# A change to a kernel

A Trainium2 kernel in Tile for eight cores. Each change is traced through the code before it is run; then its result is given, and at the end why.

## The inputs

From the reference program:

~~~python
D_MODEL = 2048
BATCH = 1
SEQ = 256
DEPTH = 2
RET_HEADS = 8
RET_QK_DIM = D_MODEL // 16
RET_V_DIM = 2 * RET_QK_DIM
RET_QK_WIDTH = RET_HEADS * RET_QK_DIM
RET_V_WIDTH = RET_HEADS * RET_V_DIM
RET_CHUNK = 128
RET_ROT_BASE = 10000.0
SWA_HEAD_DIM = 64
SWA_Q_HEADS = D_MODEL // SWA_HEAD_DIM
SWA_KV_HEADS = 8
SWA_Q_WIDTH = SWA_Q_HEADS * SWA_HEAD_DIM
SWA_KV_WIDTH = SWA_KV_HEADS * SWA_HEAD_DIM
SWA_WINDOW = 128
SWA_BLOCK = 128
IN_SPLITS = (RET_QK_WIDTH, RET_QK_WIDTH, RET_V_WIDTH, RET_V_WIDTH,
             SWA_Q_WIDTH, SWA_KV_WIDTH, SWA_KV_WIDTH, SWA_Q_WIDTH,
             D_MODEL, D_MODEL)
IN_WIDTH = sum(IN_SPLITS)
EPS = 1e-6
kernel_name = "hybrid_retention_swa_sink_adaln"
_drawn_inputs = setup_float32
def setup_float32(seed: int = 0) -> dict:
    key = jax.random.key(0)
    ks = jax.random.split(key, 14)
    d = D_MODEL
    f32 = jnp.float32
    nrm = lambda k, shape: jax.random.normal(k, shape, f32)
    return {
        "x": nrm(ks[0], (BATCH, SEQ, d)),
        "c": nrm(ks[1], (BATCH, d)),
        "norm_w": 1.0 + 0.02 * nrm(ks[2], (DEPTH, d)),
        "ada_w": nrm(ks[3], (DEPTH, d, 3 * d)) * (0.5 * d ** -0.5),
        "ada_b": 0.01 * nrm(ks[4], (DEPTH, 3 * d)),
        "w_in": nrm(ks[5], (DEPTH, d, IN_WIDTH)) * (d ** -0.5),
        "ret_gn_w": 1.0 + 0.02 * nrm(ks[6], (DEPTH, RET_V_WIDTH)),
        "attn_sinks": nrm(ks[7], (DEPTH, SWA_Q_HEADS)),
        "w_ret_o": nrm(ks[8], (DEPTH, RET_V_WIDTH, d)) * (RET_V_WIDTH ** -0.5),
        "w_swa_o": nrm(ks[9], (DEPTH, SWA_Q_WIDTH, d)) * (SWA_Q_WIDTH ** -0.5),
        "w_out": nrm(ks[10], (DEPTH, d, d)) * (d ** -0.5),
        "final_norm_w": 1.0 + 0.02 * nrm(ks[11], (d,)),
    }
def setup_float32(seed=0):
    import zlib
    import numpy as np
    out = dict(_drawn_inputs(seed))
    spreads = {}
    factors = {'norm_w': 8.0, 'ada_b': 7.167, 'ret_gn_w': 8.0, 'attn_sinks': 8.0, 'final_norm_w': 2.909}
    for name, (base, spread) in spreads.items():
        noise = np.random.default_rng([zlib.crc32(name.encode()), seed]).standard_normal(out[name].shape)
        drawn = base * np.exp(spread * noise) if base else spread * noise
        out[name] = __import__('jax').numpy.asarray(drawn.astype(out[name].dtype))
    for name, factor in factors.items():
        out[name] = (out[name] * factor).astype(out[name].dtype)
    return out
def setup_inputs():
    return {k: jnp.asarray(v).astype(jnp.bfloat16) for k, v in setup_float32(0).items()}
~~~

## The kernel

This version passes the check below. Parts that the changes do not touch are left out, as marked.

~~~python
import numpy as np
import ml_dtypes
import concourse.bass as bass
from concourse import mybir
from concourse.replica_groups import get_cc_xor_peer_info
BF = mybir.dt.bfloat16
HF = mybir.dt.float16
F32 = mybir.dt.float32
ALU = mybir.AluOpType
ACT = mybir.ActivationFunctionType
AX = mybir.AxisListType
D = 2048
EPS = 1e-6
WINDOW = 4
def input_shard_spec():
    return {}
def _tables():
    half = 64
    inv = 1.0 / (10000.0 ** np.linspace(0.0, 1.0, half, dtype=np.float32).astype(np.float64))
    pos = np.arange(256, dtype=np.float64)
    ang = inv[:, None] * pos[None, :]
    cos = np.concatenate([np.cos(ang), np.cos(ang)], 0).astype(np.float32)
# ... lines 23 to 37 left out
    ident = np.eye(128).astype(ml_dtypes.bfloat16)
    return rot, dec, mask, ident
def kernel(tc, ins, outs):
    nc = tc.nc
    PS = bass.MemoryType.PSUM
    groups = [list(range(8))]
    out = outs[0]
    if len(out.shape) == 3:
        out = out[0]
    x = ins["x"][0]
# ... lines 48 to 53 left out
    with (
        tc.tile_pool(name="wt", bufs=1) as wp,
        tc.tile_pool(name="cst", bufs=1) as cp,
        tc.tile_pool(name="xch", bufs=1) as xp_,
        tc.tile_pool(name="wk", bufs=2) as kp,
        tc.tile_pool(name="vp", bufs=1) as vp,
        tc.tile_pool(name="psP", bufs=3, space=PS) as psP,
        tc.tile_pool(name="psA", bufs=4, space=PS) as psA,
        tc.tile_pool(name="psM", bufs=1, space=PS) as psM,
    ):
        hist = []
        def load(dst, src):
            i = nc.sync.dma_start(out=dst, in_=src)
            if len(hist) >= WINDOW:
                tc.add_manual_dep(
                    i.ins, hist[-WINDOW].ins.name,
                    mybir.DependencyInfo(mybir.DependencyClass.Sync, mybir.DependencyReason.DATA),
                    reason="load window")
            hist.append(i)
        def load_cols(dst, mat, col0, width, kper=None):
            v = mat.rearrange("(k p) n -> p k n", p=128)
            if kper is None:
                kper = max(1, min(16, 1024 // width))
            for k0 in range(0, 16, kper):
                load(dst[:, k0:k0 + kper, :], v[:, k0:k0 + kper, bass.ds(sp * width + col0, width)])
        rows = cp.tile([64, 128], BF, name="rows")
        nc.vector.memset(rows[:], 0.0)
        vrow = cp.tile([32, 256], BF, name="vrow")
        nc.vector.memset(vrow[:], 0.0)
        xn = wp.tile([128, 2, 2048], BF, name="xn", tag="w_swa_o")
        xv = x.rearrange("(h p) d -> p h d", p=128)
        ident = cp.tile([128, 128], BF, name="ident")
# ... lines 86 to 89 left out
        warm = cp.tile([128, 1], F32, name="warm")
# ... lines 91 to 96 left out
        xo = cp.tile([128, 2, 256], BF, name="xo")
        NW, GN, AB, FN = 6, 8, 0, 10
        sink_b = cp.tile([128, 2, 4], BF, name="sink_b")
        def vec_rows(r0, vec2d):
            nc.sync.dma_start(out=vrow[r0:r0 + vec2d.shape[0], :], in_=vec2d[:, bass.ds(sp * 256, 256)])
        ada = ins["ada_w"]
        ada_t = {}
        def load_ada(l, part):
            t = wp.tile([128, 16, 256], BF, name="ada", tag="ada%d" % (part % 2))
            load_cols(t, ada[l], part * D, 256)
            ada_t[l, part] = t
        WA, WG, WM, WO, WS, WX = {}, {}, {}, {}, {}, {}
        def load_A(l):
            w = ins["w_in"][l]
            t = wp.tile([128, 16, 896], BF, name="wA")
            load_cols(t[:, :, 256:512], w, 6144, 256)
            v = w.rearrange("(k p) n -> p k n", p=128)
            for k0 in range(0, 16, 4):
                load(t[:, k0:k0 + 4, 0:256], v[:, k0:k0 + 4, bass.ds(sp * 128 + par * 896, 256)])
            load_cols(t[:, :, 512:576], w, 8192, 64)
            load_cols(t[:, :, 576:640], w, 8704, 64)
            load_cols(t[:, :, 640:896], w, 2048, 256)
            WA[l] = t
        def load_G(l):
            w = ins["w_in"][l]
            t = wp.tile([128, 16, 512], BF, name="wG")
            load_cols(t[:, :, 0:256], w, 4096, 256)
            load_cols(t[:, :, 256:512], w, 9216, 256)
            WG[l] = t
        def load_M(l):
            w = ins["w_in"][l]
            t = wp.tile([128, 16, 512], BF, name="wM")
            load_cols(t[:, :, 0:256], w, 11264, 256)
            load_cols(t[:, :, 256:512], w, 13312, 256)
            WM[l] = t
        def load_O(l):
            for dct, nm in ((WO, "w_ret_o"), (WS, "w_swa_o")):
                t = wp.tile([128, 16, 256], BF, name=nm)
                load_cols(t, ins[nm][l], 0, 256)
                dct[l] = t
        def load_X(l):
            t = wp.tile([128, 16, 256], BF, name="wX")
            load_cols(t, ins["w_out"][l], 0, 256)
            WX[l] = t
        SH, SC, GT = 0, 1, 2
# ... lines 142 to 147 left out
        rot = cp.tile([128, 512], F32, name="rot")
# ... lines 149 to 153 left out
        dec = cp.tile([128, 2, 128], F32, name="dec")
        nc.sync.dma_start(out=dec[:], in_=dec_d[bass.ds(sp * 128, 128), :].rearrange("p (a n) -> p a n", a=2))
        pe_po = cp.tile([128, 2], F32, name="pe_po")
        nc.sync.dma_start(out=pe_po[:], in_=par_d[bass.ds(sp, 1), :].broadcast_to([128, 2]))
        mask = cp.tile([128, 256], BF, name="mask")
        nc.sync.dma_start(out=mask[:], in_=mask_d[:, :])
        load_G(0)
        t0 = wp.tile([128, 16, 256], F32, name="t0", tag="wM")
        u0 = vp.tile([128, 16, 256], HF, name="u0", tag="v")
        junk = wp.tile([128, 4, 1024], BF, name="junk", tag="wX")
# ... lines 164 to 176 left out
        ident_f = cp.tile([128, 128], F32, name="ident_f")
        nc.vector.tensor_copy(ident_f[:], ident[:])
        ident_h = cp.tile([128, 128], HF, name="ident_h")
        nc.vector.tensor_copy(ident_h[:], ident[:])
        ones_f = cp.tile([128, 128], F32, name="ones_f")
        nc.vector.memset(ones_f[:], 1.0)
        half_f = cp.tile([128, 1], F32, name="half_f")
        nc.vector.memset(half_f[:], 0.5)
        nhalf = cp.tile([128, 1], F32, name="nhalf")
        nc.vector.memset(nhalf[:], -0.5)
        ones_b = cp.tile([128, 1], HF, name="ones_b")
        nc.vector.memset(ones_b[:], 1.0)
        sink = cp.tile([128, 2, 4], F32, name="sink")
        kz = []
        for l in range(2):
            t = cp.tile([128, 2, 256], HF, name="kz%d" % l)
# ... lines 193 to 195 left out
        crow = cp.tile([64, 128], F32, name="crow")
        nc.scalar.activation(crow[0:16, :], rows[0:16, :], ACT.Tanh, scale=0.5)
        nc.vector.scalar_tensor_tensor(crow[0:16, :], crow[0:16, :], 1.0, rows[0:16, :], ALU.add, ALU.mult)
        chl = cp.tile([64, 128], BF, name="chl")
# ... lines 200 to 203 left out
        ps_c = psM.tile([128, 64], BF, name="ps_c", tag="m")
        nc.tensor.transpose(ps_c[:], chl[:], ident[0:64, 0:64])
        cact = cp.tile([128, 16, 2], BF, name="cact")
        nc.vector.tensor_copy(cact[:].rearrange("p k t -> p t k"), ps_c[:].rearrange("p (t k) -> p t k", t=2)[:, :, 0:16])
        PW = 260
        rX = {(l, h): xp_.tile([128, 8, PW], HF, name="rX%d%d" % (l, h)) for l, h in ((1, 0), (1, 1), (2, 0))}
        rX[2, 1] = rX[1, 1]
        rR = [xp_.tile([128, 8, 2, 128], HF, name="rR%d" % h) for h in range(2)]
        rA = [xp_.tile([128, 8, 2, 128], HF, name="rA%d" % h) for h in range(2)]
        rM = [xp_.tile([128, 8, 2, 128], HF, name="rM%d" % h) for h in range(2)]
        rS = xp_.tile([128, 8, 4], F32, name="rS")
        sX = {(l, h): xp_.tile([128, PW], HF, name="sX%d%d" % (l, h)) for l in (1, 2) for h in range(2)}
        sR = [xp_.tile([128, 2, 128], HF, name="sR%d" % h) for h in range(2)]
        sA = [xp_.tile([128, 2, 128], HF, name="sA%d" % h) for h in range(2)]
        sM = [xp_.tile([128, 2, 128], HF, name="sM%d" % h) for h in range(2)]
        sS = xp_.tile([128, 4], F32, name="sS")
        rP = [xp_.tile([128, 256], HF, name="rP%d" % l) for l in range(2)]
# ... lines 221 to 223 left out
        with tc.collective(replica_groups=groups, shared_outs=shared, sems=1 + 4 + 12 + 2) as cc:
            sem_i = [0]
            def gather(dst, src, pat):
                s = cc.sems[sem_i[0]]
                sem_i[0] += 1
                inc = cc.remote_dma_broadcast_einops(dst, src, remote_sem=s, repeat=pat)
                cc.wait_inc(s, inc, acquire=[dst])
            P3 = "R p c -> S p R c"
            P4 = "R p a c -> S p R a c"
            vecs = cp.tile([128, 32, 2], F32, name="vecs")
            def matvec(l, part):
                ps = psM.tile([128, 2, 2], F32, name="ps_mod", tag="m")
                t = ada_t[l, part]
                for j in range(2):
                    for k in range(16):
                        nc.tensor.matmul(ps[:, j, :], lhsT=t[:, k, j * 128:(j + 1) * 128], rhs=cact[:, k, :],
                                         start=k == 0, stop=k == 15)
                r = kp.tile([128, 2], F32, name="modr")
                nc.vector.tensor_reduce(r[:], ps[:], AX.X, ALU.add)
                return r
            def bias(l, part):
                return vecs[:, AB + l * 3 + part, :]
            scw = {}
            gth = {}
            def mod_scale(l):
                r = matvec(l, SC)
                t = cp.tile([128, 2], F32, name="scw%d" % l)
                nc.vector.scalar_tensor_tensor(t[:], r[:], 1.0, bias(l, SC), ALU.add, ALU.add)
                nc.vector.tensor_tensor(sS[:, 0:2] if l == 0 else t[:], t[:], vecs[:, NW + l, :], ALU.mult)
                scw[l] = t
            def mod_shift(l):
                r = matvec(l, SH)
                if l == 0:
                    nc.vector.tensor_tensor(sS[:, 2:4], r[:], bias(l, SH), ALU.add)
                    gather(rS[:], sS[:], P3)
                else:
                    for j in range(2):
                        nc.vector.tensor_tensor(sX[1, 1][:, 129 * j + 128:129 * j + 129], r[:, j:j + 1],
                                                bias(l, SH)[:, j:j + 1], ALU.add)
            def mod_gate(l):
                r = matvec(l, GT)
                t = cp.tile([128, 2], F32, name="gth%d" % l)
                nc.vector.tensor_tensor(t[:], r[:], bias(l, GT), ALU.add)
                nc.vector.tensor_scalar(t[:], t[:], 0.5, None, ALU.mult)
                gth[l] = t
            clock = [0.0]
            bgs = []
            def run(gen):
                for dt in gen:
                    clock[0] += dt
                    for b in list(bgs):
                        while b[1] <= clock[0]:
                            try:
                                b[1] = max(b[1], clock[0]) + next(b[0])
                            except StopIteration:
                                bgs.remove(b)
                                break
            def back(gen, delay=0.0):
                bgs.append([gen, clock[0] + delay])
            def finish():
                for _ in bgs[0][0]:
                    pass
                bgs.pop(0)
            def finish_until(n):
                while len(bgs) > n:
                    finish()
            xT = [cp.tile([128, 2, 256], F32, name="xT%d" % l) for l in range(3)]
            def send_x(l, h):
                hs = slice(h * 128, (h + 1) * 128)
                sq = kp.tile([128, 2, 128], HF, name="sq")
                nc.scalar.activation(sq[:], xT[l][:, :, hs], ACT.Square)
                pay = sX[l, h]
                w = 129 if (l, h) == (1, 1) else 128
                if l < 2:
                    for j in range(2):
                        nc.vector.tensor_scalar(pay[:, j * w:j * w + 128], xT[l][:, j, hs], scw[l][:, j:j + 1], None, ALU.mult)
                else:
                    fx = kp.tile([128, 2, 128], HF, name="fx", tag="b256")
                    for j in range(2):
                        nc.vector.tensor_scalar(fx[:, j, :], xT[l][:, j, hs], vecs[:, FN, j:j + 1], None, ALU.mult)
                    yield
                    pt = psA.tile([128, 256], HF, name="pt_f", tag="a")
                    for j in range(2):
                        nc.tensor.transpose(pt[:, j * 128:(j + 1) * 128], fx[:, j, :], ident_h[:])
                    nc.scalar.copy(pay[:, 0:256], pt[:])
                if l == 1:
                    yield
                ps = psM.tile([128, 1], F32, name="ps_ss", tag="m")
                for j in range(2):
                    nc.tensor.matmul(ps[:], lhsT=sq[:, j, :], rhs=ones_b[:], start=j == 0, stop=j == 1)
                nc.vector.tensor_copy(pay[:, 258:260].bitcast(F32), ps[:])
                gather(rX[l, h][:].bitcast(F32), pay[:].bitcast(F32), P3)
            def stats(l, h):
                r = rX[l, h]
                ms = kp.tile([128, 1], F32, name="ms")
                nc.vector.tensor_reduce(ms[:], r[:, :, 258:260].bitcast(F32).rearrange("p a b -> p (a b)"), AX.X, ALU.add)
                nc.vector.tensor_scalar(ms[:], ms[:], 1.0 / D, EPS, ALU.mult, ALU.add)
                rn = kp.tile([128, 1], F32, name="rn")
                nc.gpsimd.tensor_tensor(rn[:], ms[:], nhalf[:], ALU.pow)
                return rn
            rbc = cp.tile([128, 256], F32, name="rbc")
            def drain(gen):
                for _ in gen:
                    pass
            def recv_x(h):
                rn = stats(1, h)
                dg = kp.tile([128, 2, 128], F32, name="dg")
                nc.vector.tensor_scalar(dg[:, 0, :], ident_f[:], rn[:], None, ALU.mult)
                ps = psM.tile([128, 128], F32, name="ps_bc", tag="m")
                nc.tensor.matmul(ps[:], lhsT=ones_f[:], rhs=dg[:, 0, :], start=True, stop=True)
                nc.scalar.copy(rbc[:, h * 128:(h + 1) * 128], ps[:])
            GR = dict(sq=(WA, 256, 2, 0), rqk=(WA, 0, 2, 2), skv=(WA, 512, 1, 4), rv=(WA, 640, 2, 5),
                      rg=(WG, 0, 2, 7), sg=(WG, 256, 2, 9), mr=(WM, 0, 2, 11), ms=(WM, 256, 2, 13))
            bt = cp.tile([128, 16], F32, name="bt")
            hbt = cp.tile([128, 16], F32, name="hbt")
            L = [{}, {}]
            done = set()
            def ltile(l, name, shape, dt=HF):
                if name not in L[l]:
                    L[l][name] = vp.tile(shape, dt, name="%s%d" % (name, l), tag=name)
                return L[l][name]
            pend = {}
            def swap(l):
                own = L[l]["own"]
                s = cc.sems[sem_i[0]]
                sem_i[0] += 1
                n_eng = set()
                for arm in tc.SwitchCoreId([mybir.EngineType.Pool]):
                    peer = get_cc_xor_peer_info(arm.logical, 1, node_id_4=arm.node_id_4)
                    cc.remote_dma(rP[l][:], own[:, 1 - arm.logical % 2, :], remote_sem=s, pid=peer.peer_pid,
                                  routing_id=peer.peer_routing_id, dma_engine_mask=peer.peer_dma_mask)
                    n_eng.add(bin(peer.peer_dma_mask).count("1"))
                assert len(n_eng) == 1
                cc.wait_inc(s, n_eng.pop(), acquire=[rP[l][:]])
                qk = ltile(l, "qk", [128, 2, 256])
                t = vp.tile([128, 2, 256], HF, name="blend")
                nc.vector.tensor_scalar(t[:, 0, :], own[:, 0, :], pe_po[:, 0:1], None, ALU.mult)
                nc.vector.tensor_scalar(t[:, 1, :], own[:, 1, :], pe_po[:, 1:2], None, ALU.mult)
                nc.vector.scalar_tensor_tensor(qk[:, 0, :], rP[l][:], pe_po[:, 1:2], t[:, 0, :], ALU.mult, ALU.add)
                nc.vector.scalar_tensor_tensor(qk[:, 1, :], rP[l][:], pe_po[:, 0:1], t[:, 1, :], ALU.mult, ALU.add)
            def proj(l, g, h=None, chunk=4):
                W, c0, nt, ti = GR[g]
                w = W[l]
                if l == 0:
                    wd = 256
                    rhs = lambda k: u0[:, k, :]
                else:
                    wd = 129 if h == 1 else 128
                    r = rX[1, h]
                    rhs = lambda k: r[:, k // 2, (k % 2) * wd:(k % 2) * wd + wd]
                ps = psP.tile([128, nt, wd], F32, name="p_" + g, tag="p")
                for t in range(nt):
                    for k in range(16):
                        nc.tensor.matmul(ps[:, t, :], lhsT=w[:, k, c0 + t * 128:c0 + (t + 1) * 128], rhs=rhs(k),
                                         start=k == 0, stop=k == 15)
                        if k % chunk == chunk - 1:
                            yield chunk * wd * 0.000516
                if l == 0:
                    evac(l, g, None, ps)
                elif h == 0 and (g, 1) not in pend:
                    pend[g, 0] = ps
                else:
                    if h == 1:
                        pend[g, 1] = True
                        nc.vector.tensor_copy(bt[:, ti:ti + nt], ps[:, :, 128])
                        if g in ("mr", "ms"):
                            nc.vector.tensor_scalar(hbt[:, ti:ti + nt], ps[:, :, 128], 0.5, None, ALU.mult)
                        if (g, 0) in pend:
                            evac(l, g, 0, pend.pop((g, 0)))
                    evac(l, g, h, ps)
            def evac(l, g, h, ps):
                W, c0, nt, ti = GR[g]
                if l == 0:
                    n, cs = 256, slice(0, 256)
                else:
                    n, cs = 128, slice(h * 128, (h + 1) * 128)
                z = ps[:, :, 0:n]
                if l == 1:
                    zt = kp.tile([128, 2, 128], F32, name="z", tag="z")
                    nc.vector.tensor_tensor(zt[:, 0:nt, :], z, rbc[:, cs].unsqueeze(1).broadcast_to([128, nt, 128]), ALU.mult)
                    z = zt[:, 0:nt, :]
                def biased(out):
                    for t in range(nt):
                        nc.scalar.activation(out[:, t, :], z[:, t, :], ACT.Identity, bias=bt[:, ti + t:ti + t + 1])
                bc2 = lambda t: t.unsqueeze(1).broadcast_to([t.shape[0], 2, n])
                if g == "sq":
                    if l == 0:
                        hi = vp.tile([128, 2, 256], HF, name="qhi", tag="rvb")
                        qs = ltile(0, "qs", [128, 4, 256])
                        nc.scalar.copy(hi[:], z)
                        for e in range(2):
                            er = slice(e * 64, e * 64 + 64)
                            nc.vector.tensor_copy(qs[0:64, e::2, :], hi[er])
                            nc.vector.tensor_tensor(qs[64:128, e::2, :], z[er], hi[er], ALU.subtract)
                    else:
                        biased(ltile(1, "qs", [128, 2, 256])[:, :, cs])
                elif g == "rqk":
                    if l == 1:
                        zb = kp.tile([128, 2, 128], F32, name="zb", tag="zb")
# ... lines 423 to 425 left out
                    a = vp.tile([128, 2, n], F32, name="rot_a")
                    b = vp.tile([128, 2, n], F32, name="rot_b")
# ... lines 428 to 433 left out
                elif g == "skv":
# ... lines 435 to 442 left out
                    else:
                        biased(kv[:, cs].unsqueeze(1))
                        nc.vector.tensor_scalar(kz[1][0:64, 0, cs], kv[0:64, cs], 0.125, None, ALU.mult)
                        nc.vector.tensor_scalar(kz[1][64:128, 1, cs], kv[0:64, cs], 0.125, None, ALU.mult)
                elif g == "rv":
                    rv = ltile(l, "rvb", [128, 2, 256])
                    if l == 0:
                        nc.scalar.copy(rv[:], z)
                    else:
                        biased(rv[:, :, cs])
                elif g in ("rg", "sg"):
                    j = 0 if g == "rg" else 2
                    th = kp.tile([128, 2, n], HF, name="th", tag="th")
                    if l == 1:
                        zb = kp.tile([128, 2, 128], F32, name="zb", tag="zb")
                        biased(zb)
                        z = zb[:]
                    nc.scalar.activation(th[:], z, ACT.Tanh, scale=0.5)
                    nc.vector.scalar_tensor_tensor(ltile(l, "gate", [128, 4, 256])[:, j:j + 2, cs], th[:], 1.0, z, ALU.add, ALU.mult)
                else:
                    tm = ltile(l, "tm", [128, 4, 256])
                    j = 0 if g == "mr" else 2
                    if l == 0:
                        nc.scalar.activation(tm[:, j:j + 2, :], z, ACT.Tanh, scale=0.5)
                    else:
                        for t in range(2):
                            nc.scalar.activation(tm[:, j + t, cs], z[:, t, :], ACT.Tanh, scale=0.5, bias=hbt[:, ti + t:ti + t + 1])
                done.add((l, g, h))
            def att(l, h):
                hs = slice(h * 128, (h + 1) * 128)
                qk, qs = L[l]["qk"], L[l]["qs"]
                n = h + 1
                gated = lambda g: (l, g, None if l == 0 else h) in done
                nk = 128 * n
                k0 = 256 - nk
                ps = psA.tile([128, 2, 128], F32, name="ps_s", tag="a")
                for i in range(n):
                    nc.tensor.matmul(ps[:, 2 - n + i, :], lhsT=qk[:, 1, i * 128:(i + 1) * 128], rhs=qk[:, 0, hs], start=True, stop=True)
                pv = psA.tile([128, 3, 128], HF, name="pv", tag="a")
                nc.tensor.transpose(pv[:, 0, :], L[l]["kv"][:, hs], ident_h[:])
                for j in range(2):
                    nc.tensor.transpose(pv[:, 1 + j, :], L[l]["rvb"][:, j, hs], ident_h[:])
                st = kp.tile([128, 2, 128], HF, name="st")
                nc.vector.tensor_tensor(st[:, 2 - n:, :], ps[:, 2 - n:, :], dec[:, 2 - n:, :], ALU.mult)
# ... lines 487 to 489 left out
                mx = kp.tile([128, 4], F32, name="mx")
                pss = []
                for p in range(2):
                    pw = psA.tile([128, 2, 256], F32, name="ps_w", tag="a")
# ... lines 494 to 505 left out
                nm = kp.tile([128, 4], F32, name="nm")
                nc.vector.tensor_tensor(mx[:], mx[:], sink[:, l, :], ALU.max)
                nc.vector.tensor_scalar(nm[:], mx[:], -1.0, None, ALU.mult)
                es = kp.tile([128, 4], F32, name="es")
                nc.vector.tensor_tensor(es[:], sink[:, l, :], nm[:], ALU.add)
                den = kp.tile([128, 4], F32, name="den")
                pb = kp.tile([128, 4, 256], HF, name="pb")
# ... lines 513 to 516 left out
                pr = psA.tile([128, 256], F32, name="pr", tag="a")
                for i in range(n):
                    nc.tensor.matmul(pr[:], lhsT=st[:, 2 - n + i, :], rhs=L[l]["vv%d" % i][:, 64:320], start=i == 0, stop=i == n - 1)
                bn = kp.tile([128, 6], F32, name="bn")
                nc.vector.bn_stats(bn[:], pr[:])
                mv = kp.tile([128, 2], F32, name="mv")
                nc.vector.bn_aggr(mv[:], bn[:])
                gn = kp.tile([128, 1], F32, name="gn")
                nc.vector.tensor_scalar(gn[:], mv[:, 1:2], 4.0, EPS / 1024, ALU.mult, ALU.add)
                nc.gpsimd.tensor_tensor(gn[:], gn[:], nhalf[:], ALU.pow)
                ro = kp.tile([128, 256], HF, name="ro", tag="b256")
# ... lines 528 to 532 left out
                pt = psA.tile([128, 4, 2, 128], HF, name="pt_p", tag="a")
# ... lines 534 to 537 left out
                pT = kp.tile([128, 4, 2, 128], HF, name="pT")
                nc.vector.tensor_copy(pT[:, 0:2, 0:n, :], pt[:, 0:2, 0:n, :])
                nc.scalar.copy(pT[:, 2:4, 0:n, :], pt[:, 2:4, 0:n, :])
                pt = psA.tile([128, 2, 128], HF, name="pt_r", tag="a")
# ... lines 542 to 544 left out
                po = psA.tile([128, 4, 64], F32, name="po", tag="a")
                for hd in range(4):
                    for b in range(n):
                        nc.tensor.matmul(po[:, hd, :], lhsT=pT[:, hd, b, :], rhs=L[l]["vv%d" % b][:, 0:64], start=b == 0, stop=b == n - 1)
                ao = kp.tile([128, 4, 64], HF, name="ao", tag="b256")
                nc.vector.tensor_tensor(ao[:], po[:], den[:].unsqueeze(2).broadcast_to([128, 4, 64]), ALU.mult)
                while not gated("rg"):
                    yield 0.3
                gate = L[l]["gate"]
                for j in range(2):
                    nc.vector.scalar_tensor_tensor(sR[h][:, j, :], pt[:, j, :], vecs[:, GN + l, j:j + 1], gate[:, j, hs], ALU.mult, ALU.mult)
                gather(rR[h][:], sR[h][:], P4)
                yield 0.9
                pa = psA.tile([128, 2, 128], HF, name="pt_a", tag="a")
                for j in range(2):
                    nc.tensor.transpose(pa[:, j, :], ao[:].rearrange("p a b -> p (a b)")[:, j * 128:(j + 1) * 128], ident_h[:])
                while not gated("sg"):
                    yield 0.3
                nc.vector.tensor_tensor(sA[h][:], pa[:], gate[:, 2:4, hs], ALU.mult)
                gather(rA[h][:], sA[h][:], P4)
            def oproj(l, h):
                hs = slice(h * 128, (h + 1) * 128)
                po = psP.tile([128, 4, 128], F32, name="po2", tag="p")
                for i, (w, r) in enumerate(((WO[l], rR[h]), (WS[l], rA[h]))):
                    for t in range(2):
                        for k in range(16):
                            nc.tensor.matmul(po[:, 2 * i + t, :], lhsT=w[:, k, t * 128:(t + 1) * 128], rhs=r[:, k // 2, k % 2, :],
                                             start=k == 0, stop=k == 15)
                            if k % 4 == 3:
                                yield 0.264
                a = kp.tile([128, 4, 128], F32, name="mga", tag="f512")
                nc.vector.scalar_tensor_tensor(a[:], L[l]["tm"][:, :, hs], 1.0, po[:], ALU.add, ALU.mult)
                nc.vector.tensor_tensor(sM[h][:], a[:, 0:2, :], a[:, 2:4, :], ALU.add)
                gather(rM[h][:], sM[h][:], P4)
            def wout(l, h):
                hs = slice(h * 128, (h + 1) * 128)
                pw = psP.tile([128, 2, 128], F32, name="pw", tag="p")
                for t in range(2):
                    for k in range(16):
                        nc.tensor.matmul(pw[:, t, :], lhsT=WX[l][:, k, t * 128:(t + 1) * 128], rhs=rM[h][:, k // 2, k % 2, :],
                                         start=k == 0, stop=k == 15)
                        if k % 4 == 3:
                            yield 0.264
                for t in range(2):
                    nc.vector.scalar_tensor_tensor(xT[l + 1][:, t, hs], pw[:, t, :], gth[l][:, t:t + 1], xT[l][:, t, hs], ALU.mult, ALU.add)
            def program():
                ms = cp.tile([128, 2], F32, name="ms0")
                ms4 = cp.tile([128, 2, 2], F32, name="ms4")
                for q in range(2):
                    xq = xn[:, :, q * 1024:(q + 1) * 1024]
                    nc.scalar.activation(junk[:, q, :], xq[:, 0, :], ACT.Square, accum_out=ms4[:, 0, q:q + 1])
                    nc.vector.scalar_tensor_tensor(junk[:, 2 + q, :], xq[:, 1, :], 1.0, xq[:, 1, :], ALU.mult, ALU.mult,
                                                   accum_out=ms4[:, 1, q:q + 1])
                nc.vector.tensor_tensor(ms[:], ms4[:, :, 0], ms4[:, :, 1], ALU.add)
                nc.vector.tensor_scalar(ms[:], ms[:], 1.0 / D, EPS, ALU.mult, ALU.add)
                rn0 = cp.tile([128, 2], F32, name="rn0")
                nc.gpsimd.tensor_tensor(rn0[:], ms[:], nhalf[:].broadcast_to([128, 2]), ALU.pow)
                dg = kp.tile([128, 2, 128], F32, name="dg")
                for h in range(2):
                    nc.vector.tensor_scalar(dg[:, h, :], ident_f[:], rn0[:, h:h + 1], None, ALU.mult)
                pxs = [psA.tile([128, 4, 2, 128], BF, name="px", tag="a") for g in range(4)]
                for h in range(2):
                    for k in range(16):
                        nc.tensor.transpose(pxs[k // 4][:, k % 4, h, :], xn[:, h, k * 128:(k + 1) * 128], ident[:])
                ps = psP.tile([128, 2, 128], F32, name="ps_bc0", tag="p")
                nc.tensor.matmul(ps[:], lhsT=ones_f[:], rhs=dg[:], start=True, stop=True)
                bc = vp.tile([128, 2, 128], F32, name="bc", tag="rot_a")
                nc.scalar.copy(bc[:], ps[:])
                ps_v = psP.tile([128, 2, 32], BF, name="ps_v", tag="p")
                for j in range(2):
                    nc.tensor.transpose(ps_v[:, j, :], vrow[:, j * 128:(j + 1) * 128], ident[0:32, 0:32])
                nc.vector.tensor_copy(vecs[:].rearrange("p a j -> p j a"), ps_v[:])
                def scale_x(g):
                    nc.vector.tensor_tensor(t0[:, 4 * g:4 * g + 4, :], pxs[g][:].rearrange("p k h n -> p k (h n)"),
                                            bc[:].rearrange("p h n -> p (h n)").unsqueeze(1).broadcast_to([128, 4, 256]), ALU.mult)
                mod_scale(0)
                scale_x(0)
                mod_shift(0)
                for g in range(1, 4):
                    scale_x(g)
                for k in range(16):
                    r = rS[:, k // 2, :]
                    if k % 2:
                        nc.vector.tensor_scalar(u0[:, k, :], t0[:, k, :], r[:, 1:2], r[:, 3:4], ALU.mult, ALU.add)
                    else:
                        nc.scalar.activation(u0[:, k, :], t0[:, k, :], ACT.Identity, scale=r[:, 0:1], bias=r[:, 2:3])
                late_loads()
                for g in ("sq", "rqk", "skv", "rv"):
                    run(proj(0, g))
                nc.vector.tensor_copy(sink[:], sink_b[:])
                back(att(0, 0), 1.5)
                back(att(0, 1), 5.5)
                run(proj(0, "rg"))
                run(proj(0, "sg"))
                px = psP.tile([128, 2, 2, 128], BF, name="pxo", tag="p")
                for j in range(2):
                    for h in range(2):
                        nc.tensor.transpose(px[:, j, h, :], xo[:, h, j * 128:(j + 1) * 128], ident[:])
                nc.vector.tensor_copy(xT[0][:].rearrange("p j (h n) -> p j h n", h=2), px[:])
                mod_gate(0)
                run(proj(0, "mr"))
                run(proj(0, "ms"))
                finish_until(0)
                run(oproj(0, 0))
                run(oproj(0, 1))
                mod_scale(1)
                run(wout(0, 0))
                g = send_x(1, 0)
                next(g)
                mod_shift(1)
                drain(g)
                run(wout(0, 1))
                drain(send_x(1, 1))
                def qv1(g, h):
                    gen = proj(1, g, h)
                    if g == "sq":
                        for _ in range(6):
                            clock[0] += next(gen)
                        recv_x(h)
                    run(gen)
                for g, h in (("sq", 0), ("rqk", 0), ("sq", 1), ("rqk", 1), ("skv", 0), ("skv", 1), ("rv", 0), ("rv", 1)):
                    qv1(g, h)
                back(att(1, 0), 2)
                back(att(1, 1), 6)
                for g in ("rg", "sg"):
                    for h in range(2):
                        run(proj(1, g, h))
                run(proj(1, "mr", 1))
                run(proj(1, "ms", 1))
                run(proj(1, "mr", 0))
                run(proj(1, "ms", 0))
                finish_until(0)
                run(oproj(1, 0))
                run(oproj(1, 1))
                mod_gate(1)
                run(wout(1, 0))
                g = send_x(2, 0)
                next(g)
                w1 = wout(1, 1)
                for _ in range(5):
                    next(w1)
                drain(g)
                drain(w1)
                drain(send_x(2, 1))
            with tc.manual_schedule(engines={mybir.EngineType.PE}):
                program()
            for h in range(2):
                rn = stats(2, h)
                ot = wp.tile([128, 8, 256], BF, name="ot", tag=("wG", "wM")[h])
                nc.vector.tensor_scalar(ot[:, 0:4], rX[2, h][:, 0:4, 0:256], rn[:], None, ALU.mult)
                nc.scalar.activation(ot[:, 4:8], rX[2, h][:, 4:8, 0:256], ACT.Copy, scale=rn[:])
                nc.sync.dma_start(out=out[h * 128:(h + 1) * 128, :], in_=ot[:].rearrange("p a b -> p (a b)"))
~~~

## The check

Each version is built for the chip and then run in the instruction-level simulator with its race detector on. The run must end, and the outputs must be finite and agree with the reference within bounds. A version can fail by a data race, a semaphore race, a deadlock, NaN or inf, wrong values, a read of memory that it has not written, or a refusal by the build. The simulator fills memory that was never written with NaN and refuses most reads of bytes that still belong to an earlier tile. Tile gives a tile its slot at its first write; tiles of one tag take their slots in the order in which the code first writes them, while other ready work may be reordered; a deadlock over slots is found when the kernel is built. The race detector takes semaphore waits and drains, with what follows from them, as order. Queue order serves between TensorE's matmuls and transposes, except in the row-tile case below; on another engine it does not order a compute instruction's write after an earlier compute instruction's read, whatever the distance. It also counts as data races, when nothing orders them, two engines on one PSUM bank and 32-partition quadrant, reads included; two matmuls from different row tiles of one tiling mode into one bank and quadrant; and two Pool instructions in which different Q7 cores both read or both write the same 16 partitions, the cores being counted from each operand's start partition. A wait on an engine's compute instruction covers its earlier compute instructions. Most reads of SBUF or PSUM bytes last written under another tensor's name are refused, padding included.

## Change 1, to the kernel above

~~~diff
--- before.py
+++ after.py
@@ -57,6 +57,7 @@
         tc.tile_pool(name="xch", bufs=1) as xp_,
         tc.tile_pool(name="wk", bufs=2) as kp,
         tc.tile_pool(name="vp", bufs=1) as vp,
+        tc.tile_pool(name="zp", bufs=6) as zp,
         tc.tile_pool(name="psP", bufs=3, space=PS) as psP,
         tc.tile_pool(name="psA", bufs=4, space=PS) as psA,
         tc.tile_pool(name="psM", bufs=1, space=PS) as psM,
@@ -239,7 +240,12 @@
                         nc.tensor.matmul(ps[:, j, :], lhsT=t[:, k, j * 128:(j + 1) * 128], rhs=cact[:, k, :],
                                          start=k == 0, stop=k == 15)
                 r = kp.tile([128, 2], F32, name="modr")
-                nc.vector.tensor_reduce(r[:], ps[:], AX.X, ALU.add)
+                if l == 0 and part != GT:
+                    rc = kp.tile([128, 2, 2], F32, name="modc")
+                    nc.scalar.copy(rc[:], ps[:])
+                    nc.gpsimd.tensor_tensor(r[:], rc[:, :, 0], rc[:, :, 1], ALU.add)
+                else:
+                    nc.vector.tensor_reduce(r[:], ps[:], AX.X, ALU.add)
                 return r
             def bias(l, part):
                 return vecs[:, AB + l * 3 + part, :]
@@ -248,13 +254,18 @@
             def mod_scale(l):
                 r = matvec(l, SC)
                 t = cp.tile([128, 2], F32, name="scw%d" % l)
-                nc.vector.scalar_tensor_tensor(t[:], r[:], 1.0, bias(l, SC), ALU.add, ALU.add)
-                nc.vector.tensor_tensor(sS[:, 0:2] if l == 0 else t[:], t[:], vecs[:, NW + l, :], ALU.mult)
+                if l == 0:
+                    nc.gpsimd.tensor_tensor(t[:], r[:], bias(l, SC), ALU.add)
+                    nc.gpsimd.tensor_scalar(t[:], t[:], 1.0, None, ALU.add)
+                    nc.gpsimd.tensor_tensor(sS[:, 0:2], t[:], vecs[:, NW + l, :], ALU.mult)
+                else:
+                    nc.vector.scalar_tensor_tensor(t[:], r[:], 1.0, bias(l, SC), ALU.add, ALU.add)
+                    nc.vector.tensor_tensor(t[:], t[:], vecs[:, NW + l, :], ALU.mult)
                 scw[l] = t
             def mod_shift(l):
                 r = matvec(l, SH)
                 if l == 0:
-                    nc.vector.tensor_tensor(sS[:, 2:4], r[:], bias(l, SH), ALU.add)
+                    nc.gpsimd.tensor_tensor(sS[:, 2:4], r[:], bias(l, SH), ALU.add)
                     gather(rS[:], sS[:], P3)
                 else:
                     for j in range(2):
@@ -267,6 +278,7 @@
                 nc.vector.tensor_scalar(t[:], t[:], 0.5, None, ALU.mult)
                 gth[l] = t
             clock = [0.0]
+            done = set()
             bgs = []
             def run(gen):
                 for dt in gen:
@@ -280,13 +292,15 @@
                                 break
             def back(gen, delay=0.0):
                 bgs.append([gen, clock[0] + delay])
-            def finish():
-                for _ in bgs[0][0]:
-                    pass
-                bgs.pop(0)
-            def finish_until(n):
-                while len(bgs) > n:
-                    finish()
+            def until(key):
+                while key not in done:
+                    for b in list(bgs):
+                        try:
+                            b[1] = clock[0] + next(b[0])
+                        except StopIteration:
+                            bgs.remove(b)
+                        if key in done:
+                            break
             xT = [cp.tile([128, 2, 256], F32, name="xT%d" % l) for l in range(3)]
             def send_x(l, h):
                 hs = slice(h * 128, (h + 1) * 128)
@@ -337,7 +351,6 @@
             bt = cp.tile([128, 16], F32, name="bt")
             hbt = cp.tile([128, 16], F32, name="hbt")
             L = [{}, {}]
-            done = set()
             def ltile(l, name, shape, dt=HF):
                 if name not in L[l]:
                     L[l][name] = vp.tile(shape, dt, name="%s%d" % (name, l), tag=name)
@@ -364,9 +377,10 @@
             def proj(l, g, h=None, chunk=4):
                 W, c0, nt, ti = GR[g]
                 w = W[l]
+                cs = slice(0, 256) if h is None else slice(h * 128, (h + 1) * 128)
                 if l == 0:
-                    wd = 256
-                    rhs = lambda k: u0[:, k, :]
+                    wd = cs.stop - cs.start
+                    rhs = lambda k: u0[:, k, cs]
                 else:
                     wd = 129 if h == 1 else 128
                     r = rX[1, h]
@@ -379,29 +393,25 @@
                         if k % chunk == chunk - 1:
                             yield chunk * wd * 0.000516
                 if l == 0:
-                    evac(l, g, None, ps)
-                elif h == 0 and (g, 1) not in pend:
-                    pend[g, 0] = ps
-                else:
-                    if h == 1:
-                        pend[g, 1] = True
-                        nc.vector.tensor_copy(bt[:, ti:ti + nt], ps[:, :, 128])
-                        if g in ("mr", "ms"):
-                            nc.vector.tensor_scalar(hbt[:, ti:ti + nt], ps[:, :, 128], 0.5, None, ALU.mult)
-                        if (g, 0) in pend:
-                            evac(l, g, 0, pend.pop((g, 0)))
-                    evac(l, g, h, ps)
-            def evac(l, g, h, ps):
+                    evac(l, g, h, ps[:])
+                    return
+                z = zp.tile([128, nt, 128], HF, name="z", tag="z")
+                nc.vector.tensor_tensor(z[:], ps[:, :, 0:128], rbc[:, cs].unsqueeze(1).broadcast_to([128, nt, 128]), ALU.mult)
+                if h == 0 and (g, 1) not in pend:
+                    pend[g, 0] = z
+                    return
+                if h == 1:
+                    pend[g, 1] = True
+                    nc.vector.tensor_copy(bt[:, ti:ti + nt], ps[:, :, 128])
+                    if g in ("mr", "ms"):
+                        nc.vector.tensor_scalar(hbt[:, ti:ti + nt], ps[:, :, 128], 0.5, None, ALU.mult)
+                    if (g, 0) in pend:
+                        evac(l, g, 0, pend.pop((g, 0))[:])
+                evac(l, g, h, z[:])
+            def evac(l, g, h, z):
                 W, c0, nt, ti = GR[g]
-                if l == 0:
-                    n, cs = 256, slice(0, 256)
-                else:
-                    n, cs = 128, slice(h * 128, (h + 1) * 128)
-                z = ps[:, :, 0:n]
-                if l == 1:
-                    zt = kp.tile([128, 2, 128], F32, name="z", tag="z")
-                    nc.vector.tensor_tensor(zt[:, 0:nt, :], z, rbc[:, cs].unsqueeze(1).broadcast_to([128, nt, 128]), ALU.mult)
-                    z = zt[:, 0:nt, :]
+                cs = slice(0, 256) if h is None else slice(h * 128, (h + 1) * 128)
+                n = cs.stop - cs.start
                 def biased(out):
                     for t in range(nt):
                         nc.scalar.activation(out[:, t, :], z[:, t, :], ACT.Identity, bias=bt[:, ti + t:ti + t + 1])
@@ -463,7 +473,7 @@
                     tm = ltile(l, "tm", [128, 4, 256])
                     j = 0 if g == "mr" else 2
                     if l == 0:
-                        nc.scalar.activation(tm[:, j:j + 2, :], z, ACT.Tanh, scale=0.5)
+                        nc.scalar.activation(tm[:, j:j + 2, cs], z, ACT.Tanh, scale=0.5)
                     else:
                         for t in range(2):
                             nc.scalar.activation(tm[:, j + t, cs], z[:, t, :], ACT.Tanh, scale=0.5, bias=hbt[:, ti + t:ti + t + 1])
@@ -562,6 +572,7 @@
                     yield 0.3
                 nc.vector.tensor_tensor(sA[h][:], pa[:], gate[:, 2:4, hs], ALU.mult)
                 gather(rA[h][:], sA[h][:], P4)
+                done.add(("att", l, h))
             def oproj(l, h):
                 hs = slice(h * 128, (h + 1) * 128)
                 po = psP.tile([128, 4, 128], F32, name="po2", tag="p")
@@ -585,7 +596,6 @@
                                          start=k == 0, stop=k == 15)
                         if k % 4 == 3:
                             yield 0.264
-                for t in range(2):
                     nc.vector.scalar_tensor_tensor(xT[l + 1][:, t, hs], pw[:, t, :], gth[l][:, t:t + 1], xT[l][:, t, hs], ALU.mult, ALU.add)
             def program():
                 ms = cp.tile([128, 2], F32, name="ms0")
@@ -620,6 +630,9 @@
                 mod_scale(0)
                 scale_x(0)
                 mod_shift(0)
+                ps_w = psP.tile([128, 512], F32, name="ps_warm", tag="p")
+                for i in range(6):
+                    nc.tensor.matmul(ps_w[:], lhsT=ident[:], rhs=xn[:, 0, 0:512], start=True, stop=True)
                 for g in range(1, 4):
                     scale_x(g)
                 for k in range(16):
@@ -642,19 +655,23 @@
                         nc.tensor.transpose(px[:, j, h, :], xo[:, h, j * 128:(j + 1) * 128], ident[:])
                 nc.vector.tensor_copy(xT[0][:].rearrange("p j (h n) -> p j h n", h=2), px[:])
                 mod_gate(0)
-                run(proj(0, "mr"))
-                run(proj(0, "ms"))
-                finish_until(0)
+                run(proj(0, "mr", 0))
+                run(proj(0, "ms", 0))
+                until(("att", 0, 0))
                 run(oproj(0, 0))
-                run(oproj(0, 1))
+                run(proj(0, "mr", 1))
+                run(proj(0, "ms", 1))
                 mod_scale(1)
+                until(("att", 0, 1))
                 run(wout(0, 0))
-                g = send_x(1, 0)
-                next(g)
+                g0 = send_x(1, 0)
+                next(g0)
+                o1 = oproj(0, 1)
+                for _ in range(5):
+                    next(o1)
+                drain(g0)
+                drain(o1)
                 mod_shift(1)
-                drain(g)
-                run(wout(0, 1))
-                drain(send_x(1, 1))
                 def qv1(g, h):
                     gen = proj(1, g, h)
                     if g == "sq":
@@ -662,18 +679,25 @@
                             clock[0] += next(gen)
                         recv_x(h)
                     run(gen)
-                for g, h in (("sq", 0), ("rqk", 0), ("sq", 1), ("rqk", 1), ("skv", 0), ("skv", 1), ("rv", 0), ("rv", 1)):
+                qv1("sq", 0)
+                qv1("rqk", 0)
+                run(wout(0, 1))
+                g1 = send_x(1, 1)
+                next(g1)
+                qv1("skv", 0)
+                drain(g1)
+                for g, h in (("rv", 0), ("rg", 0), ("sq", 1), ("rqk", 1), ("skv", 1), ("rv", 1)):
                     qv1(g, h)
                 back(att(1, 0), 2)
                 back(att(1, 1), 6)
-                for g in ("rg", "sg"):
-                    for h in range(2):
-                        run(proj(1, g, h))
+                for g, h in (("rg", 1), ("sg", 1), ("sg", 0)):
+                    run(proj(1, g, h))
                 run(proj(1, "mr", 1))
                 run(proj(1, "ms", 1))
                 run(proj(1, "mr", 0))
                 run(proj(1, "ms", 0))
-                finish_until(0)
+                until(("att", 1, 0))
+                until(("att", 1, 1))
                 run(oproj(1, 0))
                 run(oproj(1, 1))
                 mod_gate(1)
@@ -691,6 +715,11 @@
             for h in range(2):
                 rn = stats(2, h)
                 ot = wp.tile([128, 8, 256], BF, name="ot", tag=("wG", "wM")[h])
-                nc.vector.tensor_scalar(ot[:, 0:4], rX[2, h][:, 0:4, 0:256], rn[:], None, ALU.mult)
-                nc.scalar.activation(ot[:, 4:8], rX[2, h][:, 4:8, 0:256], ACT.Copy, scale=rn[:])
-                nc.sync.dma_start(out=out[h * 128:(h + 1) * 128, :], in_=ot[:].rearrange("p a b -> p (a b)"))
+                for q in range(4):
+                    qs = slice(2 * q, 2 * q + 2)
+                    if q < 3:
+                        nc.vector.tensor_scalar(ot[:, qs], rX[2, h][:, qs, 0:256], rn[:], None, ALU.mult)
+                    else:
+                        nc.scalar.activation(ot[:, qs], rX[2, h][:, qs, 0:256], ACT.Copy, scale=rn[:])
+                    nc.sync.dma_start(out=out[h * 128:(h + 1) * 128, q * 512:(q + 1) * 512],
+                                      in_=ot[:, qs].rearrange("p a b -> p (a b)"))
~~~

### Trace

1. Hunks in order.
- New SBUF pool `zp`, bufs=6.
- `matvec`: for layer 0 SH and SC, ScalarE copies `ps` to `rc`, Pool adds the two columns.
- `mod_scale`, `mod_shift`: layer 0 arithmetic moves to Pool.
- `done` moves up; `until(key)` replaces `finish`, and `att` adds its key.
- `proj`, `evac`: layer 0 may run on one half; layer 1 drains PSUM at once into fp16 `z`, tag "z", pool `zp`.
- `tm` is written in `cs`.
- `wout`: the DVE update moves inside the `t` loop.
- Six warm matmuls into `ps_warm`, tag "p".
- The program order of both layers changes.
- The output becomes four pieces and four DMAs per half.

2. Pool arithmetic. Pool cannot reach PSUM. `nc.scalar.copy(rc[:], ps[:])` brings the values to SBUF first, and `rc`, `r`, `t`, `vecs`, `sS` are all SBUF fp32. Every operand starts at partition 0 with 128 partitions, so core k always sees partitions 16k to 16k+15. The sum r + bias + 1 times the norm weight equals the old one. `vecs` is written by the `tensor_copy` from `ps_v` before `mod_scale(0)`. `sS[:, 0:2]` and `sS[:, 2:4]` are both written before `gather(rS[:], sS[:], P3)`. `scw[0]` has no reader, since `send_x` is called with l of 1 or 2. Closed.

3. Can `until` spin for ever or miss a key? `done.add(("att", l, h))` runs in the same `next` that raises StopIteration. The generator is removed and the key is present. For (0,0), `rg` and `sg` ran with h None, which is the key that `gated` tests for l=0. For layer 1, `rg` 0 goes to `pend`, `rg` 1 evacuates half 0 then half 1. `sg` 1 sets `pend[g, 1] = True`, then `sg` 0 goes straight to `evac`. Both gates are in `done` before `until`. Some attention lines and their yields are left out, so PSUM liveness there is not traceable. In the printed lines `pt_r` and at times `pa` span a yield, and `run` already interleaves both generators on the four "a" slots. No printed line closes a cycle.

4. The z slots. First writes: sq0, rqk0, skv0, rv0, rg0 are five held tiles. sq1 takes the sixth. Its `bt` copy comes from its own `ps`, then `evac` reads sq0 and sq1, freeing two. rqk1 is seventh and takes sq0's slot. skv1 and rv1 free in the same way, then rg1 clears rg0. After that sg, mr and ms with h=1 first hold at most one or two. Would five slots be needed by something emitted later? No: the sixth write depends only on `ps` and `rbc`. Exactly six suffice.

5. `rbc` before use. sq0: six yields, then `recv_x(0)`, then the last two chunks, then `z` reads `rbc[:, 0:128]`. rqk0, skv0, rv0 and rg0 follow. sq1 calls `recv_x(1)` before its `z`. Closed. fp16 `z` is already multiplied by `rbc`, so its range is normalised; `qs`, `kv`, `rvb` are fp16 anyway.

6. Shapes. Layer 0 passes `ps[:]` of [128, nt, 256], or of [128, 2, 128] for `mr` 0. `u0[:, k, cs]` gives N=128. `tm[:, j:j + 2, cs]` matches. `oproj(0, 0)` reads `tm[:, :, 0:128]`, written by `mr` 0 and `ms` 0 just before; half 1 is written before `o1`.

7. `wout`: does the DVE read of `pw[:, 0, :]` clash with matmuls into `pw[:, 1, :]`? Both lie in one 1 KiB region of one bank, all quadrants. The Trainium skill's PSUM page makes any such overlap of two engines a collision. It would be one if nothing ordered them, but they touch one tile, and Tile's bank tracker serialises two engines on one bank within a tensor. The t=1 matmuls wait for the t=0 update. Does that wait cycle? The update needs `gth[l]` and `xT[l]`; `mod_gate(0)` and `mod_gate(1)` precede on PE. In the tail, the fifth `next(w1)` emits the update then t=1, with no dependence on the undrained `g`. The t=1 start clears bits, but group 0 is complete and its data stay, as the same page states. Closed.

8. Warm matmuls. `xn` was loaded before the transposes; `ident` likewise. Output is 512 fp32, exactly one bank. All six use start=True and nothing reads the result. Tag "p" then holds ps_bc0, ps_v, ps_w; the sq tile takes ps_bc0's slot, released by the ScalarE copy. `w_swa_o` must wait for `xn`'s last reader, which precedes `late_loads`.

9. Reordered layer 0. `mod_scale(1)` precedes `send_x(1, 0)`, giving `scw[1]`. `o1` has five steps emitted with `po2` held; `drain(g0)` uses only psM. `mod_shift(1)` writes columns 128 and 257 of `sX[1, 1]`; `g1` writes 0:128, 129:257 and 258:260, then gathers. Two further `proj` tiles do not exhaust the three "p" slots, since `z` drains them at once.

10. Weight slots. wM of layer 0 is now held until `proj(0, "ms", 1)`, after `oproj(0, 0)`; w_ret_o until `o1`; wX until `wout(0, 1)`, after sq0 and rqk0 of layer 1. A load order that put M(1) before O(0), or X(1) before A(1), would cycle. `late_loads` is left out, so its order cannot be traced. Use order in the program stays M, O, X, A, G, M, O, X.

11. Cross-core reuse. Could a peer's layer 1 write to `rR[1]` meet a core still in `oproj(0, 1)`? The peer's `att(1, 1)` needs `rX[1, 1]` from that core, sent after `wout(0, 1)`, which needs `rM[1]`, sent after its `oproj(0, 1)`. `rR[0]` and `rM[0]` follow through `rX[1, 0]`. `rX[2, 1]` reuses `rX[1, 1]`: the peer needs layer 1 `rM[1]`, which follows every projection on the core's PE, and the `stats` read precedes through `rbc`. Closed.

12. Semaphore count: 1 for rS, 4 for X, 8 from attention plus 4 from oproj, 2 swaps: 19, matching `sems=1 + 4 + 12 + 2`. Each is used once, and all cores trace the same order.

13. Output. Pieces 0 to 2 on DVE, 3 on ScalarE, disjoint columns; each DMA reads [128, 512] just written. Column q*512 matches cores 2q and 2q+1.

14. Space: `zp` adds 3072 bytes and the old "z" in `kp` gave back 2048; growth is about 1 KiB.

15. Weighing. No certain fault is found. The riskiest new access is the DVE read of `pw` between two matmul groups in one bank, closed by Tile's same-bank ordering within `pw`. What remains open is the hidden load order and hidden attention yields, both deadlock risks. The forecast is a pass.

Verdict before the run: it passes the check (chance of passing: 77 in 100).

### Result

The version was refused by the build.

~~~text
ValueError: Not enough space for pool "zp" with 3 kb per partition, max_allocated=0 in MemoryType.SB. There was 2.5625 kb per partition left
Pool allocated at kernel.py:69
~~~

## Trying a fix

Step 14 counts this growth but no room. The message puts `zp` at 3 kb against 2.5625 left, 448 bytes short, after the old "z" returned 2048. Step 4 needs all six slots, so the space has to come from elsewhere: `dg` holds 1 KiB twice in `kp`, and one slot serves.

~~~diff
--- before.py
+++ after.py
@@ -342,5 +342,5 @@
             def recv_x(h):
                 rn = stats(1, h)
-                dg = kp.tile([128, 2, 128], F32, name="dg")
+                dg = vp.tile([128, 2, 128], F32, name="dg")
                 nc.vector.tensor_scalar(dg[:, 0, :], ident_f[:], rn[:], None, ALU.mult)
                 ps = psM.tile([128, 128], F32, name="ps_bc", tag="m")
@@ -610,5 +610,5 @@
                 rn0 = cp.tile([128, 2], F32, name="rn0")
                 nc.gpsimd.tensor_tensor(rn0[:], ms[:], nhalf[:].broadcast_to([128, 2]), ALU.pow)
-                dg = kp.tile([128, 2, 128], F32, name="dg")
+                dg = vp.tile([128, 2, 128], F32, name="dg")
                 for h in range(2):
                     nc.vector.tensor_scalar(dg[:, h, :], ident_f[:], rn0[:, h:h + 1], None, ALU.mult)
~~~

With `dg` in `vp`, whose bufs is 1, `kp` loses 2048 bytes and `vp` gains 1024, so 3.5625 kb stands before `zp` takes 3. Each later `dg` write waits for the previous `dg` matmul, which precedes it in PE order and needs nothing later, so no cycle arises. Values are unchanged. The left-out load order and attention yields were never reached by the build and remain the main risk of a second, hidden fault. Chance of passing: 77 in 100.

The patched version passed the check.

The run confirms that the patch frees enough space, and that no slot deadlock, race or wrong value stood behind the refusal; it was not run on a chip. It cures the fault and keeps all of the change. It gives up the second `dg` slot, so a scaling of `ident_f` cannot overlap the previous `dg` matmul. `cp` could hold `dg` as well. One sentence before the run, that the build never reached the left-out load order and attention yields, said too much. The message gives the size of `zp`, which only its tiles set, so the code with its yields had already been traced. The refusal left the slot schedule and the simulated run unchecked.

## Why change 1 failed

The rule comes from the message: a pool must fit in what the other pools leave. `modc` adds 2 × 16 bytes, or 64 with each tile padded to 32, so net growth is 3072 + 64 - 2048 = 1088 bytes. By that count the passing kernel had about 640 bytes spare, which fitted its own tiles and not this growth.

On a chip. The build refuses this version, so no program exists and nothing reaches a chip.

The trace in hindsight. Step 14 wrote "growth is about 1 KiB" and stopped, assuming a spare KiB without adding the pools. It also omitted `modc`.

The sum was within reach. With 32-byte padding, the printed tiles of the passing kernel come to about 102400 bytes in `wp`, 17792 in `cp`, 43488 in `xch`, 24192 in `wk` and 24320 in `vp`, the last taking `own`, `kv` and `vv0`/`vv1` at the sizes their slices show. That is 212192 of the roughly 208 KiB, 212992 bytes, that the Trainium skill's SBUF page gives as usable. Only about 800 bytes remain, less whatever the lines left out allocate, and the growth is larger.

Step 15 then listed only load order and attention yields as open risks and left space out. Neither was the fault: the patched version keeps the changed order and passed.

To carry over. When a change adds a multi-buffered SBUF pool, a positive net growth alone does not show that it fits: unless the spare is known, add all pools that are open together per partition, padding included, and compare with the usable limit, even for growth of about 1 KiB.
